# A change to a kernel

A Trainium2 kernel in raw Bass. Each change is traced through the code before it is run; then its result is given, and at the end why.

## The inputs

From the reference program:

~~~python
D_MODEL = 2048
BATCH = 1
SEQ = 256
DEPTH = 2
D_FOURIER = D_MODEL // 2
FOURIER_GROUPS = 8
FOURIER_GROUP_DIM = D_FOURIER // FOURIER_GROUPS
V_HEAD_DIM = 128
D_ATTN = D_MODEL // 2
N_HEADS = D_ATTN // V_HEAD_DIM
QK_NOPE_DIM = 128
QK_ROPE_DIM = 64
QK_HEAD_DIM = QK_NOPE_DIM + QK_ROPE_DIM
Q_LORA_RANK = D_MODEL // 4
KV_LORA_RANK = D_MODEL // 8
D_MIX = D_FOURIER + D_ATTN
IN_SPLITS = (D_FOURIER, D_FOURIER, Q_LORA_RANK, KV_LORA_RANK, QK_ROPE_DIM, D_ATTN)
D_IN = sum(IN_SPLITS)
ROPE_THETA = 10000.0
Q_BLOCK = 128
NORM_EPS = 1e-6
DEEPNORM_ALPHA = (2 * DEPTH) ** 0.25
DEEPNORM_BETA = (8 * DEPTH) ** -0.25
EPS = 1e-6
POOL_WINDOWS = (2, 4, 8, 16)
POOL_GROUPS = len(POOL_WINDOWS)
POOL_WIDTH = D_MODEL // 2
POOL_GC = POOL_WIDTH // POOL_GROUPS
DSA_HEADS = 16
DSA_HEAD_DIM = 64
DSA_WIDTH = DSA_HEADS * DSA_HEAD_DIM
IDX_HEADS = 16
IDX_DIM = 64
DSA_MAX_TOPK = 256
SWA_Q_HEADS = 32
SWA_KV_HEADS = 4
SWA_HEAD_DIM = 64
SWA_WIDTH = SWA_Q_HEADS * SWA_HEAD_DIM
def setup_inputs(seed=0):
    out = dict(first_inputs(seed))
    for name, value in second_inputs(seed + 1).items():
        if name != "x":
            out[name + "_2"] = value
    return out
def setup_inputs(seed=0):
    import zlib
    import numpy as np
    out = dict(_drawn_inputs(seed))
    spreads = {}
    factors = {'b_ada': 4.751,
     'q_norm': 8.0,
     'w_q_b': 3.031,
     'kv_norm': 8.0,
     'even_norm_2': 3.85,
     'even_pool_scale_2': 8.0,
     'even_q_gain_2': 8.0,
     'even_k_gain_2': 8.0,
     'odd_norm_2': 8.0,
     'odd_q_gain_2': 8.0,
     'odd_k_gain_2': 8.0,
     'odd_sinks_2': 34.63}
    for name, (base, spread) in spreads.items():
        noise = np.random.default_rng([zlib.crc32(name.encode()), seed]).standard_normal(out[name].shape)
        drawn = base * np.exp(spread * noise) if base else spread * noise
        out[name] = jnp.asarray(drawn.astype(out[name].dtype))
    for name, factor in factors.items():
        out[name] = (out[name] * factor).astype(out[name].dtype)
    return out
~~~

## The kernel

This version passes the check below. Parts that the changes do not touch are left out, as marked.

~~~python
import math
from collections import Counter
from contextlib import ExitStack
import numpy as np
import concourse.bass as bass
from concourse import mybir
F32 = mybir.dt.float32
F32R = mybir.dt.float32r
I32 = mybir.dt.int32
ALU = mybir.AluOpType
ACT = mybir.ActivationFunctionType
AX = mybir.AxisListType
D = 2048
S = 256
KT = D // 128
EPS = 1e-6
ALPHA = 4.0 ** 0.25
NEG = -3.0e38
TAKEN = -3.4e38
# ... lines 20 to 25 stand in the diff
SLACK = 4
QT, QR, KN, VV, KR, UU, PP, PT, LAT, FM = 0, 2048, 3072, 5120, 7168, 7424, 9472, 10496, 11520, 13056
RAW, SQ = 3072, 4608
T0, IQ, Q2, K2, IK2, V2, MP, RR, PT2, SCO, VI, MSK, SQ2 = (
    0, 4096, 6144, 8192, 8448, 8704, 8832, 10368, 11136, 11904, 12288, 12672, 13056)
K3, V3, KS3 = 8192, 9216, 11904
WM = SQ2 + 256
PT2X = dict(even=(IQ, IQ + 384), odd=(V3 + 512, KS3 + 512))
PLACE = dict(qn=16, kvn=24, ps=28, en=36, on=52, even_q_gain_2=68, even_k_gain_2=69, odd_q_gain_2=70, odd_k_gain_2=71)
NV = 72
class Free:
    def __init__(self, bufs):
        self.free = [(b, ()) for b in bufs]
    def get(self):
        return self.free.pop(0)
    def put(self, b, *signals):
        self.free.append((b, signals))
class Plan:
    def __init__(self):
        self.order = []
        self.count = Counter()
        self.active, self.queued = [], []
        self.jobs = []
        self.banks = Free([0, 1])
        self.pairs = Free([0, 1, 2])
# ... lines 51 to 57 stand in the diff
        self.rbuf = Free([0, 1, 2, 3])
        self.pt2buf = Free([0, 1, 2, 3])
        self.sqbuf = Free([0, 1])
        self.sm_at = 0
        self.h = [None] * KT
        self.z = [None] * KT
        self.y = [None] * KT
        self.x = {}
        self.mod = {}
        self.gate = [None] * 4
        self.gate_free = [None] * 4
        self.h_free = self.z_free = self.zw = self.mod_free = None
# ... lines 70 to 72 left out
    def tick(self, name, by=1):
        self.count[name] += by
        return (name, self.count[name])
    def step(self, kind, **s):
        self.order.append((kind, s))
        return s
# ... lines 79 to 85 left out
    def round(self):
        while self.queued and len(self.active) < WINDOW:
            self.active.append(self.queued.pop(0))
# ... lines 89 to 93 left out
    def drain(self, done=None):
        while (self.active or self.queued) and not (done and done()):
            self.round()
    def take(self, bufs):
        while not bufs.free:
            yield
        return bufs.get()
    def take_two(self, *pools):
        while any(len(p.free) < 2 for p in pools):
            yield
        return [(p.get(), p.get()) for p in pools]
    def now(self, bufs):
        while not bufs.free:
            self.round()
        return bufs.get()
    def pair_put(self, n, *signals):
        if n == 2:
            self.banks.put(2, *signals)
            self.banks.put(3, *signals)
        else:
# ... lines 114 to 119 stand in the diff
        self.step("load", slot=slot, src=job["src"], free=free)
        if job["mode"] == "split":
            hi, hfree = self.his.get()
            lo, lfree = self.los.get()
            job["hi"], job["lo"] = hi, lo
            a, b = self.tick("hi"), self.tick("lo")
            self.step("split", slot=slot, n=job["n"], hi=hi, lo=lo, ld=ld, hfree=hfree, lfree=lfree, hi_done=a)
            self.stgs.put(slot, b)
            job["split"] = b
        elif job["mode"] == "ada":
            job["dve"](job)
    def run(self):
# ... lines 132 to 147 stand in the diff
        g = {}
        n = sum(c[2] for c in cols)
        for q in range(8):
            src, at = [], 0
            for (w, c0, m) in cols:
                src.append((at, m, w, 2 * q, c0))
                at += m
            def body(job, q=q):
                if q == 0:
                    g["pair"], g["free"] = self.pairs.get()
                tok = self.tick("mm")
                self.step("mm", q=q, pair=g["pair"], free=g["free"] if q == 0 else (), split=job["split"],
                          hi=job["hi"], lo=job["lo"], units=units, h=[self.h[2 * q], self.h[2 * q + 1]])
                self.his.put(job["hi"], tok)
                self.los.put(job["lo"], tok)
                g["mm"] = tok
                self.mm_last = tok
# ... lines 165 to 170 left out
            self.jobs.append(dict(mode="split", src=src, n=n, mm=body, pre=pre if q == 0 else late if q == 3 else None,
                                  post=done if q == 7 else None))
    def direct(self, nk, src, units, base, post, Tk, pre=None):
        g = {}
        nq = nk // 2
        for q in range(nq):
            def body(job, q=q):
                free = ()
                if q == 0:
                    g["pair"], free = self.pairs.get()
                tok = self.tick("mm")
                self.step("direct", q=q, nk=nk, pair=g["pair"], free=free, ld=job["ld"], lat=Tk["lat"], slot=job["slot"],
                          units=units, base=base)
                self.stgs.put(job["slot"], tok)
                g["mm"] = tok
# ... lines 186 to 190 left out
    def ada(self, l, c0, n):
        st, out = {}, []
        per = 1024 // n
        for q in range(KT // per):
            def body(job, q=q):
                free = ()
                if q == 0:
                    st["a"], free = self.accs.get()
                    st["t"] = [None, None]
                prev = list(st["t"])
                for i in range(per):
                    st["t"][i] = self.tick("ada")
                self.step("ada", slot=job["slot"], per=per, n=n, q=q, a=st["a"], free=free, prev=prev, ld=job["ld"])
                self.stgs.put(job["slot"], st["t"][per - 1])
            def fin():
                f = c0 // 128
                acc = st["t"][per - 1]
                mm = None
                if c0 < 2 * D:
                    b, fr = self.now(self.banks)
                    mm = self.tick("ada_mm")
                    u = self.tick("mod")
                    self.step("ada_col", bank=b, free=fr, n=n, per=per, a=st["a"], acc=acc, mm=mm, f=f, o=48 * l + f,
                              add=c0 >= D, mod_free=self.mod_free)
                    for g in range(n // 512):
                        self.mod[l, c0 // 512 + g] = u
                    self.banks.put(b, u)
                else:
                    for g in range(n // 512):
                        b, fr = self.now(self.banks)
                        mm, u = self.tick("ada_mm"), self.tick("gate_row")
                        gg = c0 // 512 + g - 8
                        self.step("ada_row", bank=b, free=fr, n=n, per=per, a=st["a"], acc=acc, mm=mm, g=g, gg=gg,
                                  r=48 * l + f + 4 * g, gate_free=self.gate_free[gg])
                        self.gate[gg] = u
                        self.banks.put(b, u)
                self.accs.put(st["a"], mm)
# ... lines 228 to 233 stand in the diff
            mm = self.tick("tr_mm")
            i, ifree = self.now(self.tmps)
            a, hh, c = self.tick("tr_even" if q % 2 == 0 else "tr_odd"), self.tick("h_hi"), self.tick("h_lo")
            need = [t for k in (2 * q, 2 * q + 1) for t in (self.mod[l, 4 + k // 4], self.mod[l, k // 4])] if how == "mod" else []
            self.step("trans", q=q, how=how, bank=b, free=fr, src=toks, mm=mm, tmp=i, tfree=ifree, need=need, aff=a,
# ... lines 239 to 247 left out
    def mod_h(self, l, toks, qs=range(8)):
        self.transposed("mod", l, toks, qs)
        self.mod_free = self.h[KT - 1]
# ... lines 251 to 255 left out
    def post_norm(self, l):
        s = dict(l=l, ln=self.ln, x=self.x[1, 3], mv=self.small(4), v=self.small(2), y=self.small(2), t=self.small(2), tmp=[])
# ... lines 258 to 299 left out
        self.pbuf.free = [f for f in self.pbuf.free if f[0] != 3]
# ... lines 301 to 305 left out
    def out_post(self, l, g):
        def post(pair, mm):
            free = []
            for t in range(2):
# ... lines 310 to 312 left out
                if l < 2:
                    i, ifree = self.now(self.tmps)
                    x, st = self.tick("out_x"), self.tick("out_stat")
# ... lines 316 to 318 left out
                    self.x[t, g] = st
                elif l == 2:
                    i, ifree = self.now(self.tmps)
# ... lines 322 to 333 left out
                if g == 0:
                    self.y_rest()
                    if l < 2:
                        self.ln = self.tick("ln_landed", 32)
                        self.step("ln_load", l=l, scores=("score_mm", self.count["score_mm"]))
            self.group([(w, g * 512, 512)], B2, self.out_post(l, g), late=late)
    def mla(self, l):
        w = f"w_in{l}"
        Tk, arf = {}, []
        def begin():
            arf.extend(self.ar)
            Tk["fm"] = self.tick("fm_landed", 16)
            self.step("mla_begin", l=l, free=tuple(arf))
# ... lines 347 to 352 stand in the diff
                    Tk["sq", first + b], Tk["raw", first + b] = a, c
                    free += [c]
                if first == 4:
                    a = self.tick("kr_out")
                    self.step("kr_out", pair=pair, mm=mm, free=tuple(arf))
                    free.append(a)
# ... lines 359 to 362 left out
        def rope(dst, x, name):
            yield
            yield
            b, fr = yield from self.take(self.banks)
            mm = self.tick("rope_mm")
            self.step("rope_mm", bank=b, free=fr, dst=dst, x=x)
# ... lines 369 to 371 left out
            self.step("rope", bank=b, dst=dst, mm=mm, tmp=i, tfree=ifree, sin=a)
# ... lines 373 to 375 left out
        def latents():
            yield
            yield
            b, fr = yield from self.take(self.banks)
# ... lines 380 to 412 left out
        def fourier(g):
            b, fr = yield from self.take(self.banks)
# ... lines 415 to 423 left out
            b, fr = yield from self.take(self.banks)
# ... lines 425 to 434 left out
            b, fr = yield from self.take(self.banks)
# ... lines 436 to 476 left out
        def heads(h):
# ... lines 478 to 484 left out
            P, D, ex = [None, None], [None, None], [None, None]
# ... lines 486 to 501 left out
            for n in range(2):
                b, fr = yield from self.take(self.banks)
# ... lines 504 to 513 left out
                b, fr = yield from self.take(self.banks)
# ... lines 515 to 527 left out
    def softmax_heads(self, kind, h, Tk, qtok, ktok, ttok, rq, mask, zb):
# ... lines 529 to 531 left out
        mm = self.tick("sm_mm")
# ... lines 533 to 555 left out
        for n in range(2):
            b, fr = yield from self.take(self.banks)
# ... lines 558 to 566 left out
        b, fr = yield from self.take(self.banks)
        mm = self.tick("sv_mm")
# ... lines 569 to 576 left out
    def head_rinv(self, nb, qbase, qtoks, v, out):
        b, fr = yield from self.take(self.banks)
        mm = None
# ... lines 580 to 602 left out
    def k_norm(self, parts, sq, raw, gq, gk, Tk, second=False):
        for n, (so, ko, wo) in enumerate(parts):
            yield
            yield
            b, fr = yield from self.take(self.banks)
# ... lines 608 to 632 left out
    def even(self):
        w = "even_w_in"
        Tk, arf = {}, []
# ... lines 636 to 657 left out
        def value_iw(vi):
            b, fr = yield from self.take(self.banks)
# ... lines 660 to 717 left out
        def pooling(g):
            b, fr = yield from self.take(self.banks)
# ... lines 720 to 726 left out
            b, fr = yield from self.take(self.banks)
# ... lines 728 to 744 left out
    def odd(self):
        w = "odd_w_in"
        Tk, arf, tm = {}, [], {}
# ... lines 748 to 788 left out
    def interleave(self, n0, extra, n1, some):
        body = self.jobs[n0:]
        del self.jobs[n0:]
        out, e = [], 0
        for i, j in enumerate(body):
            due = some * (i + 1) / n1 if i < n1 else some + (len(extra) - some) * (i + 1 - n1) / (len(body) - n1)
            while e < len(extra) and e < due:
                out.append(extra[e])
                e += 1
            out.append(j)
        out += extra[e:]
        self.jobs.extend(out)
    def lead(self, pre, layer):
        n = len(self.jobs)
        begin = layer()
        def both():
            pre()
            begin()
        self.jobs[n]["pre"] = both
        return n
    def whole(self):
        self.banks.get()
        self.banks.put(0, ("ca", 1))
        begin0 = self.mla(0)
# ... lines 813 to 836 stand in the diff
            self.banks.put(b, self.tick("bias"))
        def setup():
            b1, f1 = self.banks.get()
            self.banks.put(b1, self.tick("vec"))
            b2, f2 = self.banks.get()
            self.banks.put(b2, self.tick("buckets"))
            b3, f3 = self.banks.get()
            self.banks.put(b3, self.tick("angle"))
# ... lines 845 to 851 stand in the diff
        ex = []
        for c0 in (2 * D, 2 * D + 1024):
            ex += self.ada(0, c0, 1024)
        for c0 in (0, 1024, D, D + 1024):
            ex += self.ada(1, c0, 1024)
        self.interleave(n0, ex, 52, 74)
        def pre1():
            tk, _, _ = self.post_norm(0)
            t2 = self.ln_to_h(tk[1])
            self.mod_h(1, t2)
            self.zw = self.h[KT - 1]
# ... lines 863 to 865 left out
        for c0 in (2 * D, 2 * D + 1024):
            ex += self.ada(1, c0, 1024)
        self.interleave(n1 + 4, ex, 72, 32)
        def pre2():
            tk, ss, st = self.post_norm(1)
            self.rms_to_h(st, ss, "en")
            self.zw = self.h[KT - 1]
# ... lines 873 to 884 left out
def unit(kind, bk, off, c0, n=128, t=0):
    return dict(kind=kind, bk=bk, off=off, c0=c0, n=n, t=t)
# ... lines 887 to 890 left out
class Queue:
    def __init__(self, eng):
        self.eng, self.passed = eng, {}
    def wait_ge(self, signal):
        if signal is None:
            return
        name, v = signal
        if self.passed.get(name, 0) < v:
            self.passed[name] = v
            self.eng.wait_ge(SEM[name], v)
    def wait_all(self, signals):
        for s in signals:
            self.wait_ge(s)
SEM = {}
def build(nc, A):
    with ExitStack() as ctx:
        def sb(name, shape, dt=F32):
            return ctx.enter_context(nc.sbuf_tensor(name, shape, dt))
# ... lines 909 to 915 stand in the diff
            SEM[n] = ctx.enter_context(nc.semaphore(n))
        stg = [sb(f"stg{i}", [128, 2, 512]) for i in range(NSTG)]
        whi = [sb(f"whi{i}", [128, 2, 512], F32R) for i in range(NSPLIT)]
        wlo = [sb(f"wlo{i}", [128, 2, 512], F32R) for i in range(NSPLIT)]
        X = sb("X", [128, 2, D])
        Hh = sb("Hh", [128, KT, S], F32R)
        Hl = sb("Hl", [128, KT, S], F32R)
        Z = sb("Z", [128, KT, S])
        GT = sb("GT", [128, D])
# ... lines 925 to 931 stand in the diff
        SWP = sb("SWP", [128, 128])
        HLF = sb("HLF", [128, 192])
        TRI = sb("TRI", [128, 128])
        COS = sb("COS", [128, S])
        SIN = sb("SIN", [128, S])
# ... lines 937 to 941 left out
        BCL = sb("BCL", [128, 96])
        CA = sb("CA", [128, 16])
        MOD = sb("MOD", [128, 32])
        IB = sb("IB", [128, 3])
        INVF, BLK = IB[:, 0:1], IB[:, 1:3]
# ... lines 947 to 954 left out
        scr = nc.dram_tensor("r_scratch", [32, 384], F32, kind="Internal").ap()
# ... lines 956 to 971 left out
        def acc_of(s, i):
            return AC[:, s["a"] * 1024 + i * s["n"]:s["a"] * 1024 + (i + 1) * s["n"]]
# ... lines 974 to 995 left out
        const, vec, rope_tab = ("const_landed", 144), ("vec", 1), ("rope_tab", 2)
        c_in = ("c_landed", 32)
        def sync(e):
# ... lines 999 to 1003 left out
            for kind, s in plan.order:
                if kind == "load":
                    slot = s["slot"]
                    q.wait_all(s["free"])
                    for (at, n, w, k, c0) in s["src"]:
                        if n <= 512:
                            dst = stg[slot][:, :, at:at + n]
                            src = weights[w][k * 128:(k + 2) * 128, c0:c0 + n].rearrange("(k p) n -> p k n", p=128)
                        else:
                            dst = stg[slot][:, :, :].rearrange("p k n -> p (k n)")
                            src = weights[w][k * 128:(k + 1) * 128, c0:c0 + n]
                        e.dma_start(dst, src).then_inc(SEM[f"landed{slot}"], 16)
            q.wait_ge(("out_landed", 128))
            q.wait_ge(("scr_landed", 16))
        def gpsimd(e):
            q = Queue(e)
            e.dma_start(BRW[:, :], A["b_ada"].rearrange("l (b p) -> (l b) p", p=128)).then_inc(SEM["brw_landed"], 16)
            for dst, src in (
# ... lines 1022 to 1025 left out
                e.dma_start(dst, src).then_inc(SEM["const_landed"], 16)
            for place, n, src in (("qn", 8, A["q_norm"]), ("kvn", 4, A["kv_norm"]), ("ps", 8, A["even_pool_scale_2"]),
                                  ("en", 16, A["even_norm_2"]), ("on", 16, A["odd_norm_2"])):
                at = PLACE[place]
                e.dma_start(ROWS[at:at + n, :], src.rearrange("l (b p) -> (l b) p", p=128)).then_inc(SEM["rows_landed"], 16)
            for name in ("even_q_gain_2", "even_k_gain_2", "odd_q_gain_2", "odd_k_gain_2"):
                at = PLACE[name]
                for h in range(2):
                    src = cst[0:1, 4608:4672] if name.startswith("even") and h == 0 else A[name]
                    e.dma_start(ROWS[at:at + 1, 64 * h:64 * h + 64], src).then_inc(SEM["rows_landed"], 16)
            e.dma_start(AR[0:1, 512:768].bitcast(I32), A["positions"]).then_inc(SEM["pos_landed"], 16)
            e.dma_start(AR[0:32, 384:416], A["rel_bias_2"]).then_inc(SEM["rel_landed"], 16)
            e.dma_start(SNK[:, :], bass.AP(A["odd_sinks_2"].tensor, 0, [[0, 128], [1, 32]])).then_inc(SEM["rel_landed"], 16)
            def toeplitz(dst, h0, n):
                src = bass.AP(scr.tensor, h0 * 384, [[1, 128], [384, n], [1, 256]])
                e.dma_start(dst.rearrange("p (h j) -> p h j", h=n), src).then_inc(SEM["toep_landed"], 16)
            for kind, s in plan.order:
                if kind == "setup":
                    q.wait_ge(("buckets", 1))
                    e.dma_start(scr, AR[0:32, 896:1280]).then_inc(SEM["scr_landed"], 16)
# ... lines 1046 to 1049 left out
                elif kind == "ln_load":
                    q.wait_ge(s["scores"])
                    for o, v in ((0, A["ln_g"]), (D, A["ln_b"])):
                        src = bass.AP(v.tensor, s["l"] * D, [[0, 128], [1, D]])
                        e.dma_start(ar(o, D), src).then_inc(SEM["ln_landed"], 16)
                elif kind == "even_begin":
# ... lines 1056 to 1060 left out
                    q.wait_ge(("scr_landed", 16))
                    toeplitz(ar(T0, 4096), 0, 16)
                elif kind == "odd_begin":
# ... lines 1064 to 1069 left out
                    for h in range(32):
# ... lines 1071 to 1073 left out
                        e.tensor_tensor(t, t, ar(WM, 256), ALU.add).then_inc(SEM["toep_masked"], 1)
                elif kind == "out" and s["l"] == 3:
                    t, cs = s["t"], slice(s["g"] * 512, (s["g"] + 1) * 512)
                    q.wait_ge(s["done"])
                    e.dma_start(A["out"][0, t * 128:(t + 1) * 128, cs], X[:, t, cs]).then_inc(SEM["out_landed"], 16)
        def tensor(e):
            q = Queue(e)
            q.wait_ge(c_in)
            e.transpose(PB[0][:, 0:16], ROWS[0:16, :], IDN[0:16, 0:16]).then_inc(SEM["c_mm"], 1)
            def mm(out, l, r, start, stop):
                return e.matmul(out, l, r, start=start, stop=stop, skip_group_check=True)
            for kind, s in plan.order:
                if "bank" in s and kind != "setup":
                    B = PB[s["bank"]]
                if kind == "mm":
                    q.wait_all(s["free"])
                    q.wait_ge(s["split"])
                    H, L = whi[s["hi"]], wlo[s["lo"]]
                    ins = None
                    for kk in range(2):
# ... lines 1094 to 1096 left out
                        for u in s["units"]:
                            b = PM[2 * s["pair"] + u["bk"]]
                            first = k == 0 and u["bk"] not in opened
# ... lines 1100 to 1106 left out
                            else:
                                out = b[:, u["off"]:u["off"] + u["n"]]
                                tk = slice(u["t"] * 128, u["t"] * 128 + 128)
                                mm(out, Hh[:, k, tk], wh, first, False)
                                mm(out, Hh[:, k, tk], wl, False, False)
                                ins = mm(out, Hl[:, k, tk], wh, False, k == KT - 1)
                    ins.then_inc(SEM["mm"], 1)
                elif kind == "direct":
                    q.wait_all(s["free"])
                    q.wait_ge(s["ld"])
                    q.wait_ge(s["lat"])
                    W = stg[s["slot"]]
                    ins = None
                    for kk in range(2):
                        k = 2 * s["q"] + kk
                        opened = set()
                        for u in s["units"]:
                            b = PM[2 * s["pair"] + u["bk"]]
                            first = k == 0 and u["bk"] not in opened
                            opened.add(u["bk"])
                            x = ar(LAT + (s["base"] + k) * S, S)
                            a = W[:, kk, u["c0"]:u["c0"] + 128]
                            if u["kind"] == "A":
                                ins = mm(b[:, u["off"]:u["off"] + S], a, x, first, k == s["nk"] - 1)
                            else:
                                a = bass.AP(a.tensor, a.offset, [list(a.ap[0]), [256, 2], [1, 128]])
# ... lines 1133 to 1138 stand in the diff
                    q.wait_ge(const)
                    nb, per = s["n"] // 128, s["per"]
                    for j in range(nb):
                        for m in range(per):
                            ins = mm(B[:, j:j + 1], acc_of(s, m)[:, j * 128:(j + 1) * 128], ONE[:, 0:1],
                                     j == 0 and m == 0, m == per - 1)
                    ins.then_inc(SEM["ada_mm"], 1)
                elif kind == "ada_row":
                    q.wait_all(s["free"])
                    q.wait_ge(s["acc"])
                    q.wait_ge(const)
                    g = s["g"]
                    for m in range(s["per"]):
                        mm(B[:, :], ONE[:, :], acc_of(s, m)[:, g * 512:(g + 1) * 512], m == 0, False)
# ... lines 1153 to 1156 left out
                    ins.then_inc(SEM["ada_mm"], 1)
                elif kind == "bias":
# ... lines 1159 to 1162 left out
                elif kind == "setup":
# ... lines 1164 to 1166 left out
                    e.transpose(b1[:, 0:NV], ROWS[0:NV, :], IDN[0:NV, 0:NV]).then_inc(SEM["set_mm"], 1)
                    q.wait_all(s["free"][1])
                    q.wait_ge(("rel_landed", 32))
                    q.wait_ge(const)
                    e.matmul(b2[0:32, 0:384], AR[0:32, 384:416], AR[0:32, 0:384], start=True, stop=True).then_inc(SEM["set_mm"], 1)
                    q.wait_all(s["free"][2])
                    q.wait_ge(("rope_arg", 1))
                    e.matmul(b3[:, 0:S], ONE[0:1, :], AR[0:1, 1280:1536], start=True, stop=True).then_inc(SEM["set_mm"], 1)
                elif kind == "trans":
                    q.wait_all(s["free"])
                    q.wait_ge(c_in)
                    for kk in range(2):
                        for t in range(2):
                            k = 2 * s["q"] + kk
                            q.wait_ge(s["src"][t])
# ... lines 1182 to 1184 left out
                elif kind == "rope_mm":
                    q.wait_ge(s["x"])
                    q.wait_ge(const)
                    q.wait_all(s["free"])
                    e.matmul(B[:, 0:S], ROT[:, :], ar(s["dst"], S), start=True, stop=True).then_inc(SEM["rope_mm"], 1)
                elif kind == "lat_sum":
                    q.wait_all(s["free"])
                    q.wait_ge(const)
                    n = 0
                    for (first, nb, col) in ((0, 4, 0), (4, 2, 2)):
                        for t in range(2):
                            for k in range(nb):
                                q.wait_ge(s["sq"][first + k])
# ... lines 1198 to 1204 left out
                elif kind == "fs_mm":
                    q.wait_ge(s["u"])
                    q.wait_all(s["free"])
                    q.wait_ge(const)
# ... lines 1209 to 1211 left out
                elif kind == "fc_mm":
                    q.wait_ge(s["fs"])
                    q.wait_all(s["free"])
                    T = pbuf(s["buf"])
# ... lines 1216 to 1242 left out
                elif kind == "pt_mm":
                    q.wait_ge(s["d"])
                    q.wait_all(s["free"])
                    P = pbuf(s["buf"])
# ... lines 1247 to 1296 left out
                elif kind == "qsum":
                    q.wait_ge(s["a"])
                    q.wait_ge(const)
# ... lines 1300 to 1332 left out
                elif kind == "kn_sum":
                    q.wait_ge(s["sq"])
                    q.wait_ge(const)
                    q.wait_all(s["free"])
                    for t in range(2):
                        ins = mm(B[:, 2 * t:2 * t + 2], ar(SQ2 + s["so"] + t * 128, 128), BLK, t == 0, True)
# ... lines 1339 to 1348 left out
        def scalar(e):
            q = Queue(e)
            q.wait_ge(("c_mm", 1))
            e.activation(CA[:, :], PB[0][:, 0:16], ACT.Tanh, scale=0.5).then_inc(SEM["c_tanh"], 1)
            def act(out, x, f=ACT.Copy, **k):
                return e.activation(out, x, f, **k)
            for kind, s in plan.order:
                if "bank" in s and kind != "setup":
                    B = PB[s["bank"]]
                if "pair" in s:
                    P0, P1 = PM[2 * s["pair"]], PM[2 * s["pair"] + 1]
                if kind == "split":
                    q.wait_ge(s["ld"])
# ... lines 1362 to 1367 stand in the diff
                    gg = s["gg"]
                    act(GT[:, gg * 512:(gg + 1) * 512], B[:, :]).then_inc(SEM["gate_row"], 1)
                elif kind == "setup":
                    for n, T in enumerate((SIN, COS)):
                        q.wait_ge(("rope_arg", 2 + n))
                        act(T[:, :], T[:, :], ACT.Sin).then_inc(SEM["rope_tab"], 1)
                elif kind == "trans":
                    if s["q"] % 2:
# ... lines 1376 to 1378 left out
                        for kk in range(2):
                            k = 2 * s["q"] + kk
                            out, pin = TMP[s["tmp"]][:, kk * S:(kk + 1) * S], B[:, kk * S:(kk + 1) * S]
                            if s["how"] == "mod":
                                ins = act(out, pin, ACT.Identity, bias=MOD[:, k:k + 1], scale=MOD[:, 16 + k:17 + k])
# ... lines 1384 to 1391 left out
                elif kind == "ln":
# ... lines 1393 to 1395 left out
                    act(XN[:, 1, :], X[:, 1, :], ACT.Identity, bias=sm(s["nb"], 1), scale=sm(y, 1)).then_inc(SEM["xn1"], 1)
# ... lines 1397 to 1423 left out
                elif kind == "raw_out":
                    q.wait_ge(s["raw"])
# ... lines 1426 to 1444 left out
                elif kind == "fw":
                    q.wait_ge(s["mm"])
                    q.wait_ge(s["zw"])
# ... lines 1448 to 1461 left out
                elif kind == "exp":
                    q.wait_ge(s["nmx"])
                    q.wait_all(s["bfree"])
                    for t in range(2):
                        ins = act(pbuf(s["buf"])[:, t * S:(t + 1) * S], B[:, t * S:(t + 1) * S], ACT.Exp,
                                  bias=sm(s["nm"] + t, 1), scale=SC, accum_out=sm(s["ss"] + t, 1))
# ... lines 1468 to 1472 left out
                elif kind == "av":
                    q.wait_ge(s["mm"])
                    q.wait_ge(s["zw"])
# ... lines 1476 to 1489 left out
                elif kind == "sv":
                    q.wait_ge(s["mm"])
                    q.wait_ge(s["zw"])
                    act(Z[:, s["zb"], :], B[:, 0:S]).then_inc(SEM["sv"], 1)
                elif kind == "qsq":
                    q.wait_ge(s["q"])
                    q.wait_all(s["bfree"])
                    act(ar(SQ2 + s["buf"] * 512, S), ar(s["src"], S), ACT.Square).then_inc(SEM["qsq"], 1)
                elif kind == "iq_out":
                    q.wait_ge(s["mm"])
                    q.wait_all(s["free"])
                    for m in range(2):
                        act(ar(s["dst"] + 2 * m * S, 512), (P0, P1)[m][:, :]).then_inc(SEM[s["sig"]], 1)
                elif kind == "ik_out":
# ... lines 1504 to 1507 left out
                    act(AR[0:80, VI:VI + S], P1[0:80, 0:S]).then_inc(SEM["vi_out"], 1)
# ... lines 1509 to 1512 left out
                elif kind == "p_out":
                    q.wait_ge(s["mm"])
                    q.wait_all(s["free"])
                    dst = AC[:, s["j"] * 1024:(s["j"] + 1) * 1024].rearrange("p (g t n) -> p g t n", g=2, t=2)
# ... lines 1517 to 1536 left out
        def vector(e):
            q = Queue(e)
            own = [0]
            def seen(ins):
                own[0] += 1
                ins.then_inc(SEM["ve"], 1)
                return ("ve", own[0])
            def stt(out, in0, scalar, in1, op0, op1):
                return e.scalar_tensor_tensor(out=out, in0=in0, scalar=scalar, in1=in1, op0=op0, op1=op1)
            def rsqrt(v, y, t, ready, last="ve"):
                q.wait_ge(ready)
                a = seen(e.tensor_scalar(y.bitcast(I32), v.bitcast(I32), -0.5, 1597463007.0, ALU.mult, ALU.add))
                for i in range(3):
                    q.wait_ge(a)
                    a = seen(e.tensor_tensor(t, y, y, ALU.mult))
                    q.wait_ge(a)
                    a = seen(stt(t, t, -0.5, v, ALU.mult, ALU.mult))
                    q.wait_ge(a)
                    ins = stt(y, t, 1.5, y, ALU.add, ALU.mult)
                    if i == 2 and last != "ve":
                        ins.then_inc(SEM[last], 1)
# ... lines 1558 to 1567 stand in the diff
                e.tensor_copy(VEC[:, 0:NV], b1[:, 0:NV]).then_inc(SEM["vec"], 1)
                q.wait_ge(("pos_landed", 16))
                e.tensor_copy(AR[0:1, 1280:1536], AR[0:1, 512:768].bitcast(I32)).then_inc(SEM["rope_arg"], 1)
                q.wait_ge(("set_mm", 2))
                e.tensor_copy(AR[0:32, 896:1280], b2[0:32, 0:384]).then_inc(SEM["buckets"], 1)
                q.wait_ge(("set_mm", 3))
                q.wait_ge(const)
# ... lines 1575 to 1578 left out
                for n, (dst, shift) in enumerate(((SIN, 0.0), (COS, 0.25))):
                    q.wait_ge(("angle", 1))
                    a = seen(e.tensor_scalar(ar(2048, S), ar(1536, S), 1 / (2 * math.pi), shift, ALU.mult, ALU.add))
                    q.wait_ge(a)
                    a = seen(e.tensor_scalar(ar(2048, S), ar(2048, S), MAGIC, MAGIC, ALU.add, ALU.subtract))
                    q.wait_ge(a)
                    a = seen(stt(ar(2304, S), ar(2048, S), -C1, ar(1536, S), ALU.mult, ALU.add))
                    for c in (C2, C3):
                        q.wait_ge(a)
                        a = seen(stt(ar(2304, S), ar(2048, S), -c, ar(2304, S), ALU.mult, ALU.add))
                    q.wait_ge(a)
                    a = seen(e.tensor_scalar(dst[:, :], ar(2304, S), 2 * math.pi * shift, 3.1415925, ALU.add, ALU.min))
                    q.wait_ge(a)
                    e.tensor_scalar(dst[:, :], dst[:, :], -3.1415925, None, ALU.max).then_inc(SEM["rope_arg"], 1)
            def meanvar(s, last, ready):
                mv, v = sm(s["mv"], 4), sm(s["v"], 2)
                q.wait_ge(ready)
                for t in range(2):
                    a = seen(e.bn_aggr(mv[:, 2 * t:2 * t + 2], STA[:, t, :, :]))
                q.wait_ge(a)
                a = seen(e.tensor_scalar(v, mv[:, 1::2], EPS, None, ALU.add))
                return rsqrt(v, sm(s["y"], 2), sm(s["t"], 2), a, last)
            for kind, s in plan.order:
                if "bank" in s and kind != "setup":
# ... lines 1603 to 1605 left out
                if kind == "split":
                    n = s["n"]
                    q.wait_ge(s["hi_done"])
                    q.wait_ge(s["ld"])
                    q.wait_all(s["lfree"])
                    e.tensor_tensor(wlo[s["lo"]][:, :, 0:n], stg[s["slot"]][:, :, 0:n], whi[s["hi"]][:, :, 0:n].bitcast(F32),
                                    ALU.subtract).then_inc(SEM["lo"], 1)
                elif kind == "ada":
                    q.wait_ge(s["ld"])
                    q.wait_ge(("ca", 1))
                    q.wait_all(s["free"])
                    for i in range(s["per"]):
                        k = s["per"] * s["q"] + i
                        if s["q"] == 0:
                            ins = e.tensor_scalar(acc_of(s, i), staged(s, i), CA[:, k:k + 1], None, ALU.mult)
                        else:
# ... lines 1622 to 1627 stand in the diff
                    q.wait_ge(s["mm"])
                    q.wait_ge(("bias", 1))
                    q.wait_ge(s["mod_free"])
                    ins = e.tensor_tensor(dst, B[:, 0:nb], BCL[:, o:o + nb], ALU.add)
                    if s["add"]:
                        q.wait_ge(seen(ins))
                        ins = e.tensor_scalar(dst, dst, 1.0, None, ALU.add)
                    ins.then_inc(SEM["mod"], 1)
                elif kind == "bias":
                    q.wait_ge(("bias_mm", 1))
                    e.tensor_copy(BCL[:, :], B[:, 0:96]).then_inc(SEM["bias"], 1)
                elif kind == "setup":
                    setup(s)
                elif kind == "trans":
                    T = TMP[s["tmp"]]
                    if s["q"] % 2 == 0:
# ... lines 1644 to 1646 left out
                        for kk in range(2):
                            k = 2 * s["q"] + kk
                            out, pin = T[:, kk * S:(kk + 1) * S], B[:, kk * S:(kk + 1) * S]
                            if s["how"] == "mod":
                                ins = e.tensor_scalar(out, pin, MOD[:, 16 + k:17 + k], MOD[:, k:k + 1], ALU.mult, ALU.add)
# ... lines 1652 to 1683 left out
                elif kind == "post_norm":
# ... lines 1685 to 1687 left out
                    for t in range(2):
# ... lines 1689 to 1691 left out
                        stt(X[:, t, :], X[:, t, :], y[:, t:t + 1], ar(D, D), ALU.mult, ALU.add).then_inc(SEM["post_norm"], 1)
                elif kind == "gate":
# ... lines 1694 to 1696 left out
                    stt(T[:, :], T[:, :], 1.0, pb[:, :], ALU.add, ALU.mult).then_inc(SEM["gate_in"], 1)
# ... lines 1698 to 1706 left out
                elif kind == "out":
# ... lines 1708 to 1710 left out
                    if s["l"] < 2:
                        T = TMP[s["tmp"]]
# ... lines 1713 to 1717 left out
                        stt(x, x, ALPHA, T[:, :], ALU.mult, ALU.add).then_inc(SEM["out_x"], 1)
                        q.wait_ge(s["sum"])
                        e.bn_stats(STA[:, t, g, :], x).then_inc(SEM["out_stat"], 1)
                    else:
                        e.tensor_tensor(x, pb[:, :], x, ALU.add).then_inc(SEM["out_in"], 1)
                elif kind == "raw_out":
# ... lines 1724 to 1726 left out
                    e.tensor_copy(ar(RAW + s["o"], S), (P0, P1)[b // 2][:, (b % 2) * S:(b % 2 + 1) * S]).then_inc(SEM["raw"], 1)
                elif kind == "rope":
                    T, dst = TMP[s["tmp"]], ar(s["dst"], S)
                    q.wait_ge(s["mm"])
                    q.wait_ge(rope_tab)
# ... lines 1732 to 1736 left out
                    e.tensor_tensor(dst, dst, T[:, 0:S], ALU.add).then_inc(SEM["rope"], 1)
# ... lines 1738 to 1743 left out
                elif kind == "lat_diag":
                    y = sm(s["y"], 4)
                    q.wait_ge(s["ry"])
                    q.wait_ge(const)
# ... lines 1748 to 1751 left out
                elif kind == "lat":
                    q.wait_ge(s["mm"])
                    q.wait_ge(vec)
                    for k in range(6):
                        g = PLACE["qn"] + 4 * s["l"] + k if k < 4 else PLACE["kvn"] + 2 * s["l"] + k - 4
                        o = 0 if k < 4 else S
                        q.wait_ge(s["raw"][k])
                        ins = stt(ar(LAT + k * S, S), ar(RAW + k * S, S), VEC[:, g:g + 1], B[:, o:o + S], ALU.mult, ALU.mult)
                    ins.then_inc(SEM["lat"], 1)
                elif kind == "fw":
# ... lines 1762 to 1765 left out
                    e.tensor_tensor(Z[:, g, 1:128], Z[:, g, 1:128], B[:, 129:256], ALU.add).then_inc(SEM["fw_z"], 1)
# ... lines 1767 to 1782 left out
                elif kind == "prob":
                    P = pbuf(s["buf"])
# ... lines 1785 to 1829 left out
                elif kind == "rinv_in":
                    n, v = s["n"], s["v"]
                    q.wait_ge(s["mm"])
                    e.tensor_scalar(RIW[:, v:v + n], B[:, 0:n], 1.0 / 64, EPS, ALU.mult, ALU.add).then_inc(SEM["rinv_in"], 1)
# ... lines 1834 to 1840 left out
                elif kind == "kn_diag":
# ... lines 1842 to 1849 left out
                    q.wait_ge(const)
# ... lines 1851 to 1854 left out
                elif kind == "kn":
                    k, g1, g2 = ar(s["ko"], S), s["g1"], s["g2"]
                    q.wait_ge(s["mm"])
                    q.wait_ge(s["raw"])
# ... lines 1859 to 1885 left out
                elif kind == "top_tri":
                    q.wait_ge(s["last"])
                    q.wait_ge(const)
# ... lines 1889 to 1898 left out
                elif kind == "mask":
# ... lines 1900 to 1903 left out
                    e.tensor_tensor(ar(MSK + 256, 128), ar(MSK + 256, 128), TRI[:, :], ALU.add).then_inc(SEM["mask"], 1)
                elif kind == "pw":
# ... lines 1906 to 1908 left out
                    q.wait_ge(s["zw"])
# ... lines 1910 to 1994 left out
~~~

## The check

Each version is built for the chip and then run in the instruction-level simulator with its race detector on. The run must end, and the outputs must be finite and agree with the reference within bounds. A version can fail by a data race, a semaphore race, a deadlock, NaN or inf, wrong values, a read of memory that it has not written, or a refusal by the build. The simulator fills memory that was never written with NaN and refuses most reads of bytes that still belong to an earlier tile.

## Change 1, to the kernel above

~~~diff
--- before.py
+++ after.py
@@ -20,6 +20,7 @@
 OFF = -1.0e30
 SC = 1.0 / math.sqrt(192.0)
 NSTG = 5
+EXTRA = 9
 NSPLIT = 4
 AHEAD = 3
 WINDOW = 6
@@ -51,7 +52,9 @@
         self.tmps = Free([0, 1])
         self.his = Free(range(NSPLIT))
         self.los = Free(range(NSPLIT))
-        self.stgs = Free(range(NSTG))
+        self.stgs = Free(range(NSTG + EXTRA))
+        self.starting = True
+        self.retired = []
         self.accs = Free([0, 1])
         self.pbuf = Free([0, 1, 2])
         self.ptbuf = Free([0, 1])
@@ -114,6 +117,9 @@
             self.pairs.put(n, *signals)
     def prep(self, job):
         slot, free = self.stgs.get()
+        while not self.starting and slot >= NSTG:
+            self.retired.extend(free)
+            slot, free = self.stgs.get()
         job["slot"] = slot
         ld = self.tick(f"landed{slot}", 16 * len(job["src"]))
         job["ld"] = ld
@@ -132,16 +138,20 @@
         n = len(self.jobs)
         for i in range(n + AHEAD):
             if i < n:
+                if self.jobs[i].get("last_chunk"):
+                    self.starting = False
                 self.prep(self.jobs[i])
+            if 2 <= i < n + 2 and self.jobs[i - 2]["mode"] == "pe":
+                self.jobs[i - 2]["mm"](self.jobs[i - 2])
             if i >= AHEAD:
                 j = self.jobs[i - AHEAD]
                 if j.get("pre"):
                     j["pre"]()
-                if j.get("mm"):
+                if j.get("mm") and j["mode"] != "pe":
                     j["mm"](j)
                 if j.get("post"):
                     j["post"]()
-                if j["mode"] != "ada":
+                if j["mode"] in ("split", "raw"):
                     self.round()
                     self.round()
     def group(self, cols, units, post, pre=None, late=None):
@@ -228,6 +238,38 @@
             src = (0, n, f"w_ada{l}", per * q, c0)
             out.append(dict(mode="ada", src=[src], n=n, dve=body, post=fin if q == KT // per - 1 else None))
         return out
+    def ada_pe(self, g):
+        st, out = {}, []
+        for q in range(KT // 2):
+            for half in range(2):
+                def body(job, q=q, half=half):
+                    if half == 0:
+                        st["shift"] = job
+                        if q == 0:
+                            st["bank"], st["free"] = self.now(self.banks)
+                        return
+                    other = st["shift"]
+                    mm = self.tick("adap_mm")
+                    self.step("adap", q=q, bank=st["bank"], free=st["free"] if q == 0 else (),
+                              slots=[other["slot"], job["slot"]], ld=[other["ld"], job["ld"]])
+                    self.stgs.put(other["slot"], mm)
+                    self.stgs.put(job["slot"], mm)
+                    st["mm"] = mm
+                    if q == KT // 2 - 1:
+                        st["a"], afree = self.accs.get()
+                        st["ev"] = self.tick("adap_out")
+                        self.step("adap_out", bank=st["bank"], mm=mm, a=st["a"], free=afree)
+                        self.banks.put(st["bank"], st["ev"])
+                src = (0, 512, "w_ada0", 2 * q, half * D + g * 512)
+                out.append(dict(mode="pe", src=[src], n=512, mm=body))
+        def columns():
+            b, fr = self.now(self.banks)
+            mm, u = self.tick("ada_mm"), self.tick("mod")
+            self.step("adap_col", bank=b, free=fr, a=st["a"], ev=st["ev"], mm=mm, f=4 * g)
+            self.banks.put(b, u)
+            self.accs.put(st["a"], mm)
+            self.mod[0, g] = self.mod[0, 4 + g] = u
+        return out, columns
     def transposed(self, how, l, toks, qs=range(8)):
         for q in qs:
             b, fr = self.now(self.banks)
@@ -347,6 +389,9 @@
         def raw_post(first, n):
             def post(pair, mm):
                 free = []
+                if l == 0 and first == 0:
+                    arf.extend(self.retired)
+                    arf.extend(t for slot, toks in self.stgs.free for t in toks if slot >= NSTG)
                 for b in range(n):
                     c, a = self.tick("raw"), self.tick("raw_sq")
                     self.step("raw_out", pair=pair, b=b, o=(first + b) * S, mm=mm, free=tuple(arf), raw=c)
@@ -813,24 +858,26 @@
         first, rest = self.jobs[0:24], self.jobs[24:]
         del self.jobs[:]
         tk0 = self.ln_to_h(("x_landed", 32))
-        held = []
-        for q in range(5):
-            more = self.ada(0, q * 512, 512) + self.ada(0, D + q * 512, 512) if q < 4 else []
+        ada = [self.ada_pe(q) for q in range(4)]
+        self.jobs.extend(ada[0][0])
+        def enter(q):
+            ada[q][1]()
+            self.mod_h(0, tk0, (2 * q, 2 * q + 1))
+            if q == 3:
+                self.zw = self.h[KT - 1]
+        def enter0():
+            enter(0)
+            begin0()
+        first[0]["pre"] = enter0
+        for q in range(4):
+            held = [first[8 * g + 2 * q + i] for g in range(3) for i in range(2)]
+            more = ada[q + 1][0] if q < 3 else []
             for i, j in enumerate(held):
+                self.jobs.extend(more[min(4 * i + 2 * (i > 1), 16):min(4 * i + 4 + 2 * (i > 0), 16)])
                 self.jobs.append(j)
-                self.jobs.extend(more[i * 16 // 6:(i + 1) * 16 // 6])
-            if not held:
-                self.jobs.extend(more)
-            if q == 4:
-                break
-            def pre0(q=q):
-                self.mod_h(0, tk0, (2 * q, 2 * q + 1))
-                if q == 0:
-                    begin0()
-                if q == 3:
-                    self.zw = self.h[KT - 1]
-            first[2 * q]["pre"] = pre0
-            held = [first[8 * g + 2 * q + i] for g in range(3) for i in range(2)]
+                if i == 4 and q < 3:
+                    j["pre"] = lambda q=q: enter(q + 1)
+                j["last_chunk"] = q == 3
         def setup_bias():
             b, fr = self.banks.get()
             self.step("bias", bank=b, free=fr)
@@ -845,7 +892,7 @@
             self.step("setup", bank=[b1, b2, b3], free=[f1, f2, f3])
             self.ar = (("scr_landed", 16), ("rope_tab", 2))
         self.jobs[6]["pre"] = setup_bias
-        self.jobs[12]["pre"] = setup
+        self.jobs[14]["pre"] = setup
         n0 = len(self.jobs)
         self.jobs.extend(rest)
         self.w_out(0, "w_out0")
@@ -909,7 +956,7 @@
         plan = Plan().whole()
         names = sorted(plan.count)
         names += ["x_landed", "c_landed", "const_landed", "brw_landed", "rows_landed", "pos_landed", "rel_landed",
-                  "scr_landed", "out_landed", "c_mm", "c_tanh", "c_act", "ca", "set_mm", "rope_arg", "rope_tab",
+                  "scr_landed", "out_landed", "c_mm", "c_tanh", "c_act", "ca", "cz", "set_mm", "rope_arg", "rope_tab",
                   "bias_mm", "ve", "ae"]
         SEM.clear()
         for n in names:
@@ -925,7 +972,9 @@
         AC = sb("AC", [128, D])
         TMP = [sb(f"TMP{i}", [128, 512]) for i in range(2)]
         AR = sb("AR", [128, 14080])
+        stg += [AR[:, 3072 + i * 1024:4096 + i * 1024].rearrange("p (k n) -> p k n", k=2) for i in range(EXTRA)]
         RX = sb("RX", [128, 768])
+        CZ = RX[:, 0:512].rearrange("p (k n) -> p k n", k=16)
         IDN = sb("IDN", [128, 128])
         ONE = sb("ONE", [128, 128])
         ROT = sb("ROT", [128, 128])
@@ -1133,6 +1182,25 @@
                                 ins = mm(b[:, u["off"]:u["off"] + 256], x[:, u["t"] * 128:u["t"] * 128 + 128], a,
                                          first, k == s["nk"] - 1)
                     ins.then_inc(SEM["mm"], 1)
+                elif kind == "adap":
+                    q.wait_all(s["free"])
+                    q.wait_ge(("cz", 1))
+                    for half in range(2):
+                        q.wait_ge(s["ld"][half])
+                    for i in range(2):
+                        k = 2 * s["q"] + i
+                        for half in range(2):
+                            o = 64 * half + 32 * i
+                            ins = mm(B[o:o + 32, :], CZ[:, k, :], stg[s["slots"][half]][:, i, :], s["q"] == 0, s["q"] == KT // 2 - 1)
+                    ins.then_inc(SEM["adap_mm"], 1)
+                elif kind == "adap_col":
+                    q.wait_all(s["free"])
+                    q.wait_ge(s["ev"])
+                    q.wait_ge(const)
+                    x = acc_of(dict(a=s["a"], n=512), 0)
+                    for j in range(4):
+                        ins = mm(B[:, 2 * j:2 * j + 2], x[:, j * 128:(j + 1) * 128], BLK, j == 0, True)
+                    ins.then_inc(SEM["ada_mm"], 1)
                 elif kind == "ada_col":
                     q.wait_all(s["free"])
                     q.wait_ge(s["acc"])
@@ -1362,6 +1430,10 @@
                     q.wait_all(s["hfree"])
                     n = s["n"]
                     act(whi[s["hi"]][:, :, 0:n], stg[s["slot"]][:, :, 0:n]).then_inc(SEM["hi"], 1)
+                elif kind == "adap_out":
+                    q.wait_ge(s["mm"])
+                    q.wait_all(s["free"])
+                    act(acc_of(dict(a=s["a"], n=512), 0), B[:, :]).then_inc(SEM["adap_out"], 1)
                 elif kind == "ada_row":
                     q.wait_ge(s["mm"])
                     q.wait_ge(s["gate_free"])
@@ -1558,10 +1630,14 @@
                         return None
                     a = seen(ins)
                 return a
+            z = seen(e.memset(CZ[:, :, :], 0.0))
             q.wait_ge(("c_tanh", 1))
             a = seen(stt(CA[:, :], CA[:, :], 1.0, PB[0][:, 0:16], ALU.add, ALU.mult))
             q.wait_ge(a)
             e.tensor_scalar(CA[:, :], CA[:, :], 0.5, None, ALU.mult).then_inc(SEM["ca"], 1)
+            q.wait_ge(z)
+            q.wait_ge(("ca", 1))
+            e.tensor_copy(CZ[:, :, 0], CA[:, :]).then_inc(SEM["cz"], 1)
             def setup(s):
                 b1, b2, b3 = (PB[b] for b in s["bank"])
                 q.wait_ge(("set_mm", 1))
@@ -1622,6 +1698,15 @@
                             q.wait_ge(s["prev"][i])
                             ins = stt(acc_of(s, i), staged(s, i), CA[:, k:k + 1], acc_of(s, i), ALU.mult, ALU.add)
                         ins.then_inc(SEM["ada"], 1)
+                elif kind == "adap_col":
+                    f = s["f"]
+                    q.wait_ge(s["mm"])
+                    q.wait_ge(("bias", 1))
+                    e.tensor_tensor(MOD[:, f:f + 4], B[:, 0:8:2], BCL[:, f:f + 4], ALU.add)
+                    dst = MOD[:, 16 + f:20 + f]
+                    a = seen(e.tensor_tensor(dst, B[:, 1:8:2], BCL[:, 16 + f:20 + f], ALU.add))
+                    q.wait_ge(a)
+                    e.tensor_scalar(dst, dst, 1.0, None, ALU.add).then_inc(SEM["mod"], 1)
                 elif kind == "ada_col":
                     nb, f, o = s["n"] // 128, s["f"], s["o"]
                     dst = MOD[:, f:f + nb]
~~~

### Trace

**1. The diff, in order.**
- `EXTRA = 9`; `self.stgs` holds slots 0..13; adds `starting`, `retired`.
- `prep`: after start-up, slots 5..13 are popped and their signals kept.
- `run`: `last_chunk` ends start-up; "pe" jobs issue `mm` two trips after prep; only split and raw jobs call `round`.
- `ada_pe`: steps `adap`, `adap_out`, `adap_col`; one bank, one acc, semaphores `adap_mm`, `adap_out`, `ada_mm`, `mod`.
- `raw_post`: layer 0, block 0 adds retired signals to `arf`.
- `whole`: new order of ada and the first 24 jobs; `setup` moves to `jobs[14]`.
- `build`: semaphore `cz`; `stg` views on AR 3072..12288; `CZ` on RX 0..512.
- Tensor: `adap`, `adap_col`. Scalar: `adap_out`. Vector: memset and fill of CZ, and `adap_col`.

**2. Job order.** `ada[0]` is jobs 0..15. With six held jobs the slices of `more` are [0:4], [4:10], [10:14], [14:16], then empty twice, so all 16 appear once. For q=0: pe 16..19, `first[0]` at 20, pe 21..26, `first[1]` at 27, pe 28..31, `first[8]` at 32, pe 33..34, `first[9]` at 35, `first[16]` at 36, `first[17]` at 37. The last pe (34) is issued at i=36; `enter(1)` is the pre of job 36, at i=39. `st["a"]` and `st["ev"]` exist by then. `enter0` runs at i=23, after job 15 was issued at i=17. Chunk q reads `h` 4q..4q+3, which `mod_h(0, tk0, (2q, 2q+1))` makes. `j["pre"]` overwrites any pre of `first[16]`; the calls that could give one are left out.

**3. Can `stgs.get()` find an empty list?** A pe pair holds its slots until the second half's body, so about four are out at once, against 14. The last pe of chunk q=2 sits four jobs before `first[6]` and is released two trips after its prep. So at prep of `first[6]` all 14 slots are free and five are real. Later direct jobs hold slots as before. It does not run dry.

**4. Extra slots against AR.** They cover 3072 to 3072+9·1024 = 12288. Setup writes end at 2304+256 = 2560, and FM starts at 13056. The first printed writer in the range is `raw_out` at RAW = 3072. Its post belongs to `first[7]`, which comes after `first[6]` cleared `starting`. Is any extra slot still out then? No: every earlier pe body has run and each split put its slot back in prep. So each slot is either in `retired` or in `stgs.free`, and both go into `arf`. Split slots carry the `lo` signal; the `lo` op waits `hi_done`, so the scalar read is covered too. The scalar half of `raw_out` waits `s["raw"]`, behind the vector's waits. `kr_out` gets `tuple(arf)` after the extension. The third group's writer is left out, but its post comes later still.

**5. Landing semaphores.** `ld = self.tick(f"landed{slot}", ...)` puts landed5..13 into `plan.count`, hence `names`. A reload waits `s["free"]`, the last reader's signal, and that reader had waited for the full landing. Two loads of one slot are never in flight together.

**6. Banks.** `whole` leaves [1, 0(ca)]. Job 0's body takes bank 1 at i=2; `setup_bias` at i=9 takes 0 and returns it. At i=17 the pe body runs before the pre, so bank 1 is back with `adap_out` when `setup` pops 0, 1, 0 with signals bias, adap_out, vec. At i=18 the next pe takes bank 1 behind `buckets`. `enter(0)` then uses bank 0 alternately for columns and transposes, each put back at once. `now` never has to spin with nothing active, and every wait names a step earlier in the plan, so no cycle appears.

**7. `adap` arithmetic.** `k = 2q+i` matches the loaded rows `k*128:(k+2)*128` in `stg[...][:, i, :]`. `CZ[:, k, :]` is [128, 32], with column 0 = CA[:, k] and the rest zero. Outputs are at partitions 0, 32 for shift and 64, 96 for scale, 512 fp32 wide: one bank. Does start at q=0 clear a neighbour? The Trainium skill's PSUM page puts the zero region at bank × written quadrants, and each of the four groups owns one quadrant, so they stay independent. At q=7 all 128 partitions hold data, so `B[:, :]` in `adap_out` reads nothing unwritten. Different column tiles may share a bank, and the TensorE page allows output starts at 0/32/64/96 and says matmuls complete in order, so the last one's increment covers four. Whether the builder infers the tile at 96 is not printed.

**8. `adap_col`.** `mm(B[:, 2j:2j+2], x block, BLK)` sums partitions by half if BLK marks the two 64-partition halves, as `kn_sum` with its 1/64 suggests; its constants are not printed. j=0 clears the bank's bits and later columns overwrite. Even columns give shift for MOD f..f+3, odd ones scale for 16+f..19+f, with BCL f and 16+f; `1.0` is added to scale only. `mod[0, g]` and `mod[0, 4+g]` match the keys `trans` asks for.

**9. The shift add has no increment.** `e.tensor_tensor(MOD[:, f:f+4], ...)` signals nothing. The third vector op increments `mod`, and the VectorE queue is strict FIFO; the third op also waits for the second, which starts behind the first. Nothing on the vector reads the shift in between. The held-start rules concern starts, and the drain between ops keeps completions in order. Readers on other engines wait `mod`. Bank reuse waits the same signal, after both PSUM reads. It closes.

**10. CZ.** The memset is `ve` 1; the copy waits `z` and `("ca", 1)`, so both earlier writes have landed. Tensor waits `("cz", 1)`. The last CZ read is in `ada[3]`. RX's other users are left out; users driven by projection results come behind tensor work later in queue order. An RX write before that is not visible.

**11. Accumulators.** `accs.get()` is at the last half and `put` in `columns`, one held at a time. The later ada jobs come after `enter(3)`. `adap_out` waits `afree`, and `adap_col` waits `ev`.

**12. Weighing.** No printed line yields a fault. The riskiest access is the `raw_out` write over staging bytes in AR, closed by the two `arf.extend` lines. The remaining doubts are the builder's view of outputs at partition 96, unseen users of RX, and a pre lost on `first[16]`. A pass is forecast.

Verdict before the run: it passes the check (chance of passing: 76 in 100).

### Result

The version passed the check. It also gave the right result on a Trainium2 chip.

## Why change 1 passed

A near version failed with a data race:

~~~text
RaceCondition: Single-core race (core 0)
WRITE(AR) without proper synchronization with prior op WRITE(AR) that updates landed5 to 128, but this WRITE only waited on landed5 >= 112. The prior op is SDMA packets on HWDGE queue of SP (qSPDynamicHW) engines 0,1,2,3,4,5,6,7,8,9,10,11,12,13,14,15 (#100 on engine 0).
Prior Instruction I-197 :  SP DMACopy wait:S[lo]>=15 out=[dt.float32@AR_set+3072:[[14080, 128], [1, 1024]]] in=[dt.float32@in_w_ada_set+4096:[[6144, 128], [1, 1024]]] queue=qSPDynamicHW mode=Copy oob_is_err=True cce_op=AluOpType.bypass single_packet=False ant_dge_precooked=True  update:S[landed5]+=16
[cut]
~~~

From that version to this one:

~~~diff
--- before.py
+++ after.py
@@ -55,4 +55,5 @@
         self.stgs = Free(range(NSTG + EXTRA))
         self.starting = True
+        self.retired = []
         self.accs = Free([0, 1])
         self.pbuf = Free([0, 1, 2])
@@ -118,5 +119,5 @@
         slot, free = self.stgs.get()
         while not self.starting and slot >= NSTG:
-            self.arf0.extend(free)
+            self.retired.extend(free)
             slot, free = self.stgs.get()
         job["slot"] = slot
@@ -137,7 +138,7 @@
         n = len(self.jobs)
         for i in range(n + AHEAD):
-            if i < n and self.jobs[i].get("first"):
-                self.jobs[i]["first"]()
             if i < n:
+                if self.jobs[i].get("last_chunk"):
+                    self.starting = False
                 self.prep(self.jobs[i])
             if 2 <= i < n + 2 and self.jobs[i - 2]["mode"] == "pe":
@@ -382,5 +383,4 @@
         w = f"w_in{l}"
         Tk, arf = {}, []
-        self.arf0 = arf
         def begin():
             arf.extend(self.ar)
@@ -390,4 +390,7 @@
             def post(pair, mm):
                 free = []
+                if l == 0 and first == 0:
+                    arf.extend(self.retired)
+                    arf.extend(t for slot, toks in self.stgs.free for t in toks if slot >= NSTG)
                 for b in range(n):
                     c, a = self.tick("raw"), self.tick("raw_sq")
@@ -875,4 +878,5 @@
                 if i == 4 and q < 3:
                     j["pre"] = lambda q=q: enter(q + 1)
+                j["last_chunk"] = q == 3
         def setup_bias():
             b, fr = self.banks.get()
@@ -891,7 +895,4 @@
         self.jobs[14]["pre"] = setup
         n0 = len(self.jobs)
-        def started():
-            self.starting = False
-        rest[0]["first"] = started
         self.jobs.extend(rest)
         self.w_out(0, "w_out0")
~~~

The extra staging slots lie in AR from 3072, exactly where `raw_out` later writes RAW. Two things must hold. No load may enter an extra slot once the `raw_out` waits are fixed, and those waits must cover every earlier use.

`j["last_chunk"] = q == 3` clears `starting` at the prep of `first[6]`. The post of `first[7]` runs four trips later, and only there do the two `arf.extend` lines collect retired and still-free signals, before `tuple(arf)` is taken.

The near version cleared `starting` at `rest[0]`. `interleave(n0, ex, 52, 74)` gives `due` = 74/52 at i = 0, so two `ex` jobs stand before `rest[0]` and could still take extra slots. I-197 is such a load: AR+3072, 1024 columns, w_ada at column 4096 = 2·D, the first gate chunk. It is slot 5's eighth DMA (128 = 8·16), and the other write had waited only for seven (112). If `first[6]` is prepared at trip p, the post of `first[7]` is at p+4 and that load's prep at p+6. Later `self.arf0.extend(free)` calls could not change a tuple already taken.

The second instruction is cut; likely it is `raw_out`. The deciding rule, from message and code: a write over staging bytes must be ordered after that slot's last reader and after its full landing; here by a wait for a signal that covers that reader, which had itself waited for the full landing.

The trace in hindsight. The forecast was right. Step 4 decided it: range 3072..12288, `starting` cleared before the post of `first[7]`, every slot in `retired` or `stgs.free`. It never looked at the two `ex` jobs before `rest[0]`, though the early clear covers them.

Step 9 is false in "the drain between ops keeps completions in order": the VectorE page calls DRAIN a start-to-start gap, "**not** a data-visibility fence". The check passed with that add unsignalled.

Recounted and right: slices 4, 6, 4, 2; last pe 34; `enter(1)` at i=39; setup's banks 0, 1, 0.

Steps 8 and 10, and the doubt about `first[16]`, rested on left-out lines. The pass on simulator and chip settles the output at partition 96, BLK, the other RX users and that pre for this program.

To carry over. When idle memory is lent as staging and waits are frozen into a tuple at planning time, check that the last prep able to take a lent slot, interleaved jobs and look-ahead included, comes before the tuple is taken.
